# A change to a kernel

A Trainium2 kernel in raw Bass. Each change is traced through the code before it is run; then its result is given, and at the end why.

## The inputs

From the reference program:

~~~python
D_MODEL = 1024
BATCH = 1
SEQ = 256
DEPTH = 1
N_MIXERS = 2
RMS_EPS = 1e-6
GN_EPS = 1e-6
NEG_INF = -1e30
NSA_HEADS = 16
NSA_HEAD_DIM = 64
NSA_KV_GROUPS = 4
NSA_Q_PER_GROUP = NSA_HEADS // NSA_KV_GROUPS
NSA_WIDTH = NSA_HEADS * NSA_HEAD_DIM
NSA_KV_WIDTH = NSA_KV_GROUPS * NSA_HEAD_DIM
CMP_BLOCK = 32
CMP_STRIDE = 16
CMP_HIDDEN = 256
SLC_BLOCK = 64
SLC_TOPN = 16
SLC_Q_BLOCK = 32
WIN_SIZE = 512
WIN_Q_BLOCK = 128
FORCED_SCORE = 1e3
NSA_PROJ = NSA_WIDTH + 6 * NSA_KV_WIDTH + 3 * NSA_HEADS + 3 * NSA_WIDTH
REL_BUCKETS = 32
REL_MAX_DIST = 128
RET_HEADS = 4
RET_QK_DIM = 256
RET_V_DIM = 512
RET_QK_WIDTH = RET_HEADS * RET_QK_DIM
RET_WIDTH = RET_HEADS * RET_V_DIM
RET_CHUNK = 128
ROPE_BASE = 10000.0
RET_PROJ = 2 * RET_QK_WIDTH + 2 * RET_WIDTH
DEPTH_2 = 2
D_MIX = D_MODEL
SB_WIDTH = D_MIX // 2
CONV_WIDTH = D_MIX - SB_WIDTH
SB_HEAD_DIM = 64
SB_HEADS = SB_WIDTH // SB_HEAD_DIM
CONV_K = 3
Q_BLOCK = 128
D_FF = 7 * D_MODEL // 2
N_EXPERTS = 8
TOP_K = 2
def setup_inputs(seed=0):
    out = dict(first_inputs(seed))
    for name, value in second_inputs(seed + 1).items():
        if name != "x":
            out[name + "_2"] = value
    return out
def setup_inputs(seed=0):
    import zlib
    import numpy as np
    out = dict(_drawn_inputs(seed))
    spreads = {}
    factors = {'q_norm_g_2': 5.585,
     'k_norm_g_2': 4.736,
     'conv_b_2': 3.216,
     'attn_out_g_2': 2.892,
     'ple_norm_g_2': 81.075,
     'conv_out_g_2': 3.533,
     'ffn_norm_g_2': 4.069}
    for name, (base, spread) in spreads.items():
        noise = np.random.default_rng([zlib.crc32(name.encode()), seed]).standard_normal(out[name].shape)
        drawn = base * np.exp(spread * noise) if base else spread * noise
        out[name] = __import__('jax').numpy.asarray(drawn.astype(out[name].dtype))
    for name, factor in factors.items():
        out[name] = (out[name] * factor).astype(out[name].dtype)
    return out
~~~

## The kernel

This version passes the check below. Parts that the changes do not touch are left out, as marked.

~~~python
from contextlib import ExitStack
import numpy as np
import concourse.bass as bass
from concourse import mybir
F32 = mybir.dt.float32
F32R = mybir.dt.float32r
I32 = mybir.dt.int32
U32 = mybir.dt.uint32
ALU = mybir.AluOpType
ACT = mybir.ActivationFunctionType
AX = mybir.AxisListType.X
P = 128
S = 256
NT = S // P
D = 1024
KD = D // P
NB = 512
KU = 4
NH, DH, NG = 16, 64, 4
RG = NH // NG
KV0, G0, Z0 = NH * DH, NH * DH + 6 * NG * DH, NH * DH + 6 * NG * DH + 3 * NH
# ... lines 22 to 27 stand in the diff
LREV = 384
SHIFTS = 3
SH = 8
FF = 3584
# ... lines 32 to 35 left out
SPL = 3
AHEAD = SPL - 1
UNITS_ROUND = 2 * NFB * 2 + FF // (KU * P) * 2
# ... lines 39 to 50 left out
def weight_units():
    def block(m, c0, n=NB, kt=KD):
        return [(m, k, min(KU, kt - k), c0, n) for k in range(0, kt, KU)]
    def ffn(w1, w3, w2):
        out = []
        for b in range(NFB):
            out += block(w1, b * NB) + block(w3, b * NB)
        for k in range(0, FF // P, KU):
# ... lines 59 to 69 stand in the diff
    def mix(i):
        out = []
        for b in range(6):
            out += block(("w_in_2", i), b * NB)
        return out + [(("w_o_2", i), k, KU, c, NB) for k in (KU, 0) for c in (0, NB)]
    def ple(i):
        gate = [block(("ple_gate_w_2", i), c) for c in (0, NB)]
        proj = [block(("ple_proj_w_2", i), c, kt=2) for c in (0, NB)]
        return sum(proj + gate if i else [gate[0], proj[0], gate[1], proj[1]], [])
    before = nsa + mix(0) + ffn("dense_w1_2", "dense_w3_2", "dense_w2_2") + ple(0) + mix(1)
# ... lines 80 to 86 stand in the diff
        at += n
    out["ple1"] = out["ffn1"]
    return out
def build(nc, t, out):
# ... lines 91 to 97 stand in the diff
        nblk += n
# ... lines 99 to 109 stand in the diff
    last_ple_end = [1, 2, 4, 6]
    for j in range(4):
        block_end[B["ple0"] + j] = U["ple0"] + ple_end[j]
    before, per_round, after = weight_units()
    assert len(before) == U["ffn1"] and len(per_round) == UNITS_ROUND
    with ExitStack() as ctx:
        def sb(name, shape, dt=F32, scope=ctx):
            return scope.enter_context(nc.sbuf_tensor(name, shape, dt))
        def fill(name, used, scope=ctx):
# ... lines 119 to 123 left out
        whi = sb("whi", [P, SPL, KU * NB], F32R)
        wlo = sb("wlo", [P, SPL, KU * NB], F32R)
# ... lines 126 to 128 left out
        xh, xl = xx[:, :, 0, :], xx[:, :, 1, :]
# ... lines 130 to 134 left out
        ident, ntri, nones, negm, stri, ones, place_ = (part("square")[:, i * P:(i + 1) * P] for i in range(7))
# ... lines 136 to 142 left out
        st = sb("st", [P, 64])
        epst = sb("epst", [P, 1])
        nround = sb("nround", [1, 1], I32)
        fill("common_end", 256 + 32 + 32)
# ... lines 147 to 155 stand in the diff
            vs = sb("vs", [P, 2, NT, NG * DH], scope=nsa)
            cbias = sb("cbias", [P, NT, NH, NC_], scope=nsa)
            cmpw = sb("cmpw", [P, CB + 6 * DH], scope=nsa)
            pos2 = cmpw[:, 0:CB].rearrange("p (a m) -> p a m", a=2)
            w2k = cmpw[:, CB:CB + 4 * DH].rearrange("p (j s d) -> p j s d", j=2, s=2)
            w2v = cmpw[:, CB + 4 * DH:].rearrange("p (j d) -> p j d", j=2)
            kcT = sb("kcT", [P, NG * NC_], scope=nsa)
            gate = sb("gate", [P, NT, 3 * NH], scope=nsa)
            cst = sb("cst", [P, 3, NT * NH], scope=nsa)
            grow = sb("grow", [P, NT, NH], scope=nsa)
            ast_ = sb("ast", [P, 16, 3, RG], scope=nsa)
            fill("nsa_end", 4 * (NT * NH * NC_ + CB + 6 * DH + NG * NC_ + NT * 3 * NH + 3 * NT * NH + NT * NH
                                 + 16 * 3 * RG) + 16, scope=nsa)
            with ExitStack() as early:
                with ExitStack() as a:
                    oh = sb("oh", [SHIFTS * (NBUCK + 1), 512 + LREV + SHIFTS * NH], scope=a)
# ... lines 172 to 186 stand in the diff
                ob = sb("ob", [P, NT, D], scope=late)
                sg = sb("sg", [P, 2, RG, S], scope=late)
                pT = sb("pT", [P, 2, RG, NT, P], scope=late)
                zt = sb("zt", [P, NT, NB], scope=late)
# ... lines 191 to 249 left out
        ps = ctx.enter_context(nc.psum_tensor("ps", [P, 8, NB], F32))
# ... lines 251 to 254 left out
        def sem(name, each_round=0):
            per[name] = each_round
            return ctx.enter_context(nc.semaphore(name))
        unit_loaded = [sem(f"unit_loaded{s}", 16 * UNITS_ROUND // RAW) for s in range(RAW)]
        high_done, low_done, half_used = (sem(n, 2 * UNITS_ROUND) for n in ("high_done", "low_done", "half_used"))
        banks_free = [sem(f"banks_free{i}", BLOCKS_ROUND // 2) for i in range(2)]
# ... lines 261 to 299 left out
        q_turned = sem("q_turned")
# ... lines 301 to 327 left out
        window_high = sem("window_high")
        hc_turned = sem("hc_turned")
        rev_stored = sem("rev_stored")
        kcvc_product = sem("kcvc_product")
        cmp_scores = sem("cmp_scores")
# ... lines 333 to 341 left out
        z_done = sem("z_done")
# ... lines 343 to 366 left out
        con_loaded = sem("con_loaded")
        cmp_loaded = sem("cmp_loaded")
        oh_loaded = sem("oh_loaded")
        rev_ready = sem("rev_ready")
        xl_done = sem("xl_done")
        qT_done = sem("qT_done")
# ... lines 373 to 378 stand in the diff
        pT_done = sem("pT_done")
        yl_done = sem("yl_done")
        qk_normed = sem("qk_normed")
# ... lines 382 to 387 left out
        class Prog:
# ... lines 389 to 393 left out
            def through(self, b):
                end = block_end[b] if not (self.post and b >= B["ple1"]) else U["ple1"] + last_ple_end[b - B["ple1"]]
                return self.at(half_used, 2 * end)
            def freed(self, b):
                count = len([x for x in range(b % 2, b + 1, 2) if x not in z_blocks])
# ... lines 399 to 404 stand in the diff
        def dense_out(T, half):
            return ps[:, 2 * half + T, :]
        spread_place = ps[:, pair(B["ffn0"] + 1), 0:S]
# ... lines 408 to 422 left out
        def factor(T):
            return st[:, 8 + T:9 + T]
# ... lines 425 to 433 left out
        def _(sp):
# ... lines 435 to 440 left out
            def load(u, unit, e=None):
                n = unit[2] * unit[4]
                s = u % RAW
                if u >= RAW:
                    sp.wait_ge(low_done, g.at(low_done, 2 * (u - RAW + 1)))
                src = t["w_moe"][bass.ds(e, 1), u - U["ffn1"], :, 0:n].rearrange("a p n -> p (a n)") \
                    if e is not None else t["w_fixed"][u if not g.post else u - U["ple1"] + len(before), :, 0:n]
                sp.dma_start(raw[:, s, 0:n], src).then_inc(unit_loaded[s], 16)
# ... lines 449 to 496 left out
        @block_.gpsimd
        def _(pool):
            def small(semaphore, dst, src):
# ... lines 500 to 505 stand in the diff
            pool.wait_ge(rev_ready, 1)
            pool.dma_start(bias_dram, revb[:].unsqueeze(1).broadcast_to([NH, P, LREV])).then_inc(rev_stored, 16)
            pool.wait_ge(rev_stored, 16)
            pool.wait_ge(window_low, 1)
            pool.dma_start(bias[:], bass.AP(tensor=bias_dram.tensor, offset=P - 1,
                                            ap=[[LREV - 1, P], [P * LREV, NH], [1, S]])).then_inc(bias_loaded, 16)
            pool.wait_ge(o_evac, 1)
            small(postg_loaded, postg[:], t["post_norm_gain"][0:1].broadcast_to([P, D]))
            for i in range(2):
                pool.wait_ge(mixl_done, 2 * i + 2)
                small(p_loaded, pt_in[:], t["pt"][i])
                if i == 0:
# ... lines 518 to 520 left out
                    pool.dma_start(tokens_dram.rearrange("a p d -> p a d"),
                                   zeros[:].unsqueeze(1).broadcast_to([P, 2 * NE + 1, D])).then_inc(rows_cleared, 16)
# ... lines 523 to 553 left out
            pool.tensor_tensor(h[:], h[:], y_low[:], ALU.add).then_inc(low_added, 1)
# ... lines 555 to 559 left out
        def _(act):
            g = Prog()
            def step(ins):
                g.n += 1
                ins.then_inc(act_step, 1)
                act.wait_ge(act_step, g.n)
            AC = nc.scalar.activation
            def split_to(u, then=None):
                while g.split <= u:
                    v = g.split
                    n = unit_columns(v, g.post)
                    act.wait_ge(unit_loaded[v % RAW], g.at(unit_loaded[v % RAW], 16 * (v // RAW + 1)))
                    for half in range(2):
                        if v >= SPL:
                            last = half if unit_columns(v - SPL, g.post) == n else 1
                            act.wait_ge(half_used, g.at(half_used, 2 * (v - SPL) + last + 1))
                        c = slice(half * n // 2, (half + 1) * n // 2)
                        if then and half and v == u:
                            then()
                        AC(whi[:, v % SPL, c], raw[:, v % RAW, c], ACT.Copy).then_inc(high_done, 1)
                    g.split += 1
# ... lines 581 to 600 left out
            def start_router(u):
# ... lines 602 to 605 left out
                AC(p_high_1[:], pt_in[:], ACT.Copy).then_inc(ph_done, 1)
                split_to(u + 1)
                for half in range(2):
                    b = B["o1"] + 2 + half
                    c = slice(half * NB, (half + 1) * NB)
                    for T in range(NT):
                        if half and T == 0:
                            act.wait_ge(h_row, 1)
                        else:
                            act.wait_ge(banks_free[b % 2], g.freed(b))
# ... lines 616 to 641 left out
            def flat(x):
                return x.rearrange("p a n -> p (a n)")
            def evac(b, dst, src=None, func=ACT.Copy):
                act.wait_ge(half_used, g.through(b))
                AC(dst, both(b) if src is None else src, func).then_inc(banks_free[b % 2], 1)
            def evac_scaled(b, k, dst, n=NB, func=ACT.Copy):
                act.wait_ge(half_used, g.through(b))
                act.wait_ge(factor_done, k + 1)
                for T in range(NT):
                    ins = AC(dst[:, T], ps[:, pair(b) + T, 0:n], func, scale=factor(T))
                ins.then_inc(banks_free[b % 2], 1)
            act.wait_ge(first_gain_loaded, 16)
            for half in range(2):
                act.wait_ge(xt_loaded[half], 16)
                for q in range(2):
                    for j in tiles(half, q):
# ... lines 658 to 670 stand in the diff
            for T in range(NT):
                for s in range(2):
# ... lines 673 to 685 stand in the diff
                    for s in range(2):
                        AC(kd[:, i, T, :, s, :], ps[:, pair(b) + T, 0:NG * DH].rearrange("p (g d) -> p g d", d=DH),
# ... lines 688 to 717 stand in the diff
            def att(i):
                if 1 <= i < 16:
                    k = i - 1
# ... lines 721 to 724 left out
                    src = ps[:, 4 + 2 * (k % 2):6 + 2 * (k % 2), :].rearrange(
                        "p b (r t n) -> p (b r) t n", r=2, t=NT)
                    AC(pT[:, k % 2, :, 0:T + 1, :], src[:, :, 0:T + 1, :], ACT.Copy).then_inc(pT_done, 1)
# ... lines 728 to 754 left out
            for i in range(2):
# ... lines 756 to 762 left out
                act.wait_ge(half_used, g.through(b))
# ... lines 764 to 774 left out
            def copy_part(b, dst, free, n):
                act.wait_ge(half_used, g.through(b))
# ... lines 777 to 797 left out
            def expert(last_extra):
                ub, bb, fb = U["ffn1"], B["ffn1"], NFB
                def turn(f):
                    act.wait_ge(hidden_turned, g.at(hidden_turned, f + 1))
                    AC(mTh[:, f * KU:(f + 1) * KU, :], ps[:, 6 + f % 2, :].rearrange("p (k n) -> p k n", k=KU),
                       ACT.Copy).then_inc(hidden_high, 1)
# ... lines 804 to 822 left out
            def mix(i):
# ... lines 824 to 886 left out
                for j in range(2):
                    ins = AC(xh[:, mix_tile(2 + j), :].rearrange("p (t n) -> p t n", t=NT), pv_place(j), ACT.Copy,
                             scale=ogain[:, i, 2 + j:3 + j])
# ... lines 890 to 950 left out
        def _(dve):
            g = Prog()
            def step(ins):
                g.n += 1
                ins.then_inc(dve_step, 1)
                dve.wait_ge(dve_step, g.n)
            V = nc.vector
            def split_to(u):
                while g.split <= u:
                    v = g.split
                    n = unit_columns(v, g.post)
                    for half in range(2):
                        dve.wait_ge(high_done, g.at(high_done, 2 * v + half + 1))
                        c = slice(half * n // 2, (half + 1) * n // 2)
                        V.tensor_tensor(wlo[:, v % SPL, c], raw[:, v % RAW, c], whi[:, v % SPL, c].bitcast(F32),
                                        ALU.subtract).then_inc(low_done, 1)
                    g.split += 1
            def split_half():
                v, half = g.split, g.half
                c = slice(half * KU * NB // 2, (half + 1) * KU * NB // 2)
                dve.wait_ge(high_done, 2 * v + half + 1)
                V.tensor_tensor(wlo[:, v % SPL, c], raw[:, v % RAW, c], whi[:, v % SPL, c].bitcast(F32),
                                ALU.subtract).then_inc(low_done, 1)
                g.split, g.half = v + half, 1 - half
            def invert_root(k):
                dve.wait_ge(root_done, k + 1)
                V.reciprocal(st[:, 8:10], st[:, 2:4]).then_inc(factor_done, 1)
# ... lines 978 to 990 left out
            for half in range(2):
                for q in range(2):
                    dve.wait_ge(xh_done, normed(0, half, q))
                    for j in tiles(half, q):
                        ins = V.scalar_tensor_tensor(out=xl[:, j, :], in0=xt[:, j, :], scalar=gains[:, 0, j:j + 1],
# ... lines 996 to 1012 stand in the diff
                    q = slice(s * DH, (s + 1) * DH)
                    src = ps[q, 4 + 2 * kv:6 + 2 * kv, :].rearrange("p b n -> p (b n)")
# ... lines 1015 to 1032 stand in the diff
                    ins = V.tensor_copy(
                        hcR[:, half, j, :].rearrange("p (g r c) -> p g r c", g=2, r=RG),
# ... lines 1035 to 1050 stand in the diff
                    ps[:, 4 + j, 0:NT * 8 * NC_].rearrange("p (t i c) -> p t i c", t=NT, i=8),
                    cbias[:].rearrange("p t (i j) c -> p j t i c", j=2)[:, j], ALU.add)
            step(ins)
            lcv = lc[:].rearrange("p t h c -> p (t h) c")
            step(V.tensor_reduce(cst[:, 0, :], lcv, AX, ALU.max))
# ... lines 1056 to 1062 stand in the diff
            step(V.reciprocal(cst[:, 2, :], cst[:, 1, :]))
# ... lines 1064 to 1074 stand in the diff
                        src.rearrange("p (h d) -> p h d", d=DH),
# ... lines 1076 to 1082 stand in the diff
                    T, half = (i // 2) % 2, (i // 4) % 2
                    grp = 2 * half + i % 2
                    nk = (T + 1) * P
                    dve.wait_ge(scores_done, i + 1)
# ... lines 1087 to 1102 left out
                if i >= 2 and (i - 2) % 2:
# ... lines 1104 to 1114 left out
                    V.tensor_tensor(
                        ob[:, T, half * NB:(half + 1) * NB].rearrange("p (h d) -> p h d", d=DH),
                        ps[:, 2 + (k // 2) % 2, :].rearrange("p (h d) -> p h d", d=DH),
                        gs.unsqueeze(2).broadcast_to([P, 8, DH]), ALU.mult).then_inc(o_evac, 1)
            def z_product(n):
                br, half = n // 2, n % 2
                dve.wait_ge(z_done, n + 1)
                dve.wait_ge(o_evac, max(1, 2 * (n - 1) + 1))
                c = slice(half * NB, (half + 1) * NB)
                if br == 0:
                    V.tensor_tensor(y[:, :, c], zt[:], ob[:, :, c], ALU.mult).then_inc(z_used, 1)
                else:
                    step(V.tensor_tensor(ob[:, :, c], zt[:], ob[:, :, c], ALU.mult))
                    V.tensor_tensor(y[:, :, c], y[:, :, c], ob[:, :, c], ALU.add).then_inc(z_used, 1)
                dve.wait_ge(z_used, n + 1)
            def y_low_part(half):
                dve.wait_ge(yh_done, half + 1)
                V.tensor_tensor(xl[:, half * KU:(half + 1) * KU, :],
                                ps[:, 4 + 2 * half:6 + 2 * half, :].rearrange("p b (k n) -> p (b k) n", n=S),
                                xh[:, half * KU:(half + 1) * KU, :].bitcast(F32),
# ... lines 1135 to 1141 stand in the diff
                elif kind == "y":
                    z_product(i)
                elif kind == "z" and i < 23:
# ... lines 1145 to 1152 left out
            for i in range(2):
# ... lines 1154 to 1156 left out
                dve.wait_ge(half_used, g.through(b))
# ... lines 1158 to 1162 left out
                if i == 0:
                    dve.wait_ge(post_squares, 2)
                    V.tensor_scalar(st[:, 4:6], st[:, 4:6], 1.0 / D, EPS, ALU.mult, ALU.add).then_inc(post_summed, 1)
            dve.wait_ge(post_product, 2)
            for b in (B["nsa_out"], B["nsa_out"] + 1):
                dve.wait_ge(banks_free[b % 2], g.freed(b))
# ... lines 1169 to 1177 left out
            def dense():
                ub, bb = U["ffn0"], B["ffn0"]
                cols = dense_cols.unsqueeze(1).broadcast_to([P, 4, S])
# ... lines 1181 to 1185 left out
                def low(f):
                    dve.wait_ge(hidden_high, f + 1)
                    V.tensor_tensor(hTl[:, f * KU:(f + 1) * KU, :], hidden,
                                    hTh[:, f * KU:(f + 1) * KU, :].bitcast(F32), ALU.subtract).then_inc(hidden_low, 1)
                for f in range(NFB):
# ... lines 1191 to 1194 left out
                    dve.wait_ge(half_used, g.through(b))
# ... lines 1196 to 1200 left out
                    dve.wait_ge(banks_free[b % 2], g.freed(b))
                    V.tensor_tensor(gate_, gate_, cols, ALU.mult).then_inc(gate_scaled, 1)
# ... lines 1203 to 1207 left out
                    dve.wait_ge(half_used, g.through(b))
# ... lines 1209 to 1226 left out
            def expert(extra):
                ub, bb = U["ffn1"], B["ffn1"]
                def turn(f):
                    dve.wait_ge(hidden_high, g.at(hidden_high, NFB + f + 1))
                    k = slice(f * KU, (f + 1) * KU)
                    V.tensor_tensor(mTl[:, k, :], ps[:, 6 + f % 2, :].rearrange("p (k n) -> p k n", k=KU),
                                    mTh[:, k, :].bitcast(F32), ALU.subtract).then_inc(hidden_low, 1)
# ... lines 1234 to 1526 left out
        def _(pe):
            g = Prog()
            mm = nc.tensor.matmul
            def turn(dst, src, idn=None):
                return nc.tensor.transpose(dst, src, ident if idn is None else idn)
            def split_view(u, nk, n):
                s = u % SPL
                return (whi[:, s, 0:nk * n].rearrange("p (k n) -> p k n", k=nk),
                        wlo[:, s, 0:nk * n].rearrange("p (k n) -> p k n", k=nk))
            def products(u, nk, n, hi, lo, k0, outs, first, last, middle=None, halves=(0, 1), norm=None):
                wh, wl = split_view(u, nk, n)
                for half in halves:
                    if half and middle:
                        middle()
                    ks = range(half * nk // 2, (half + 1) * nk // 2)
# ... lines 1542 to 1565 left out
                    pe.wait_ge(low_done, g.at(low_done, 2 * u + half + 1))
# ... lines 1567 to 1569 left out
                    ins.then_inc(half_used, 1)
            def tile_of(x):
                return lambda k, T: x[:, k, T * P:(T + 1) * P]
            def block(u, b, hi, lo, kt=KD, n=NB, nt=NT, units=None, norm=None, between=None):
                bank = pair(b)
                outs = [ps[:, bank + T, 0:n] for T in range(nt)]
                start_block(b)
                ku = units or KU
                nu = -(-kt // ku)
                for i in range(nu):
                    if i and between:
                        between()
                    products(u + i, min(ku, kt - i * ku), n, hi, lo, i * ku, outs, i == 0, i == nu - 1,
                             (lambda: turn_rows(norm, 1)) if norm and i == 0 else None, norm=norm)
            def start_block(b):
                back = b - 2 if b - 2 not in z_blocks else B["z"] - (2 if (b - B["z"]) % 2 == 0 else 1)
                if back >= 0:
                    pe.wait_ge(banks_free[back % 2], g.freed(back))
# ... lines 1588 to 1593 left out
            def turn_rows(k, half):
                if k in (2, 5):
# ... lines 1596 to 1598 left out
                    else:
                        pe.wait_ge(banks_free[b % 2], g.freed(b))
# ... lines 1601 to 1611 left out
                for j, T in pairs:
                    if (k, half, j, T) == (5, 1, KU, 1):
                        pe.wait_ge(banks_free[b % 2], g.freed(b))
# ... lines 1615 to 1622 left out
            for T in range(NT):
                for c in range(0, NC_, SHIFTS):
                    i0 = 256 + P * T - CS * c - (CB - 1)
                    o = (T * NC_ + c) * NH
                    ins = mm(ps[:, 5, o:o + SHIFTS * NH], oh[:, i0:i0 + P], tabx[:], start=True, stop=True)
# ... lines 1628 to 1638 stand in the diff
                               kc2[:, T, a].rearrange("p s d -> p (s d)"))
            ins.then_inc(kc_turned, 1)
            block(U["q"] + 2, B["q"] + 1, *X)
            block(U["kv_s"], B["kv_s"], *X)
            pe.wait_ge(banks_free[(B["q"]) % 2], g.freed(B["q"]))
# ... lines 1644 to 1651 stand in the diff
            for i in range(2):
                for a in range(NG):
                    for T in range(NT):
# ... lines 1655 to 1715 stand in the diff
                    k = i - 2
# ... lines 1717 to 1722 stand in the diff
                        o = ps[:, 2 + (k // 2) % 2, (k % 2) * RG * DH + r * DH:(k % 2) * RG * DH + (r + 1) * DH]
                        rr = (r % 2) * 2 + r // 2
                        for kt in range(T + 1):
# ... lines 1726 to 1764 left out
            for k in range(2):
                for i in range(2):
                    if k == 0:
                        if i == 0:
                            pe.wait_ge(z_done, 6)
# ... lines 1770 to 1775 left out
            def unit_T(u, b, v, norm=None):
                if v == 0:
                    start_block(b)
                wh, wl = split_view(u, KU, NB)
                for half in range(2):
                    if norm is not None and v == 0 and half:
                        turn_rows(norm, 1)
                    ks = range(half * KU // 2, (half + 1) * KU // 2)
                    pe.wait_ge(high_done, g.at(high_done, 2 * u + half + 1))
# ... lines 1785 to 1823 left out
            def wide_unit(u, b, v):
                if v == 0:
                    start_block(b)
                wh, wl = split_view(u, KU, NB)
                for half in range(2):
                    ks = range(half * KU // 2, (half + 1) * KU // 2)
# ... lines 1830 to 2004 left out
            def last_ple():
# ... lines 2006 to 2016 left out
                for T in range(NT):
                    o, rows = ps[:, pair(b) + T, :], slice(T * P, (T + 1) * P)
                    for u in (ub + 4, ub + 5):
                        wh, wl = split_view(u, KU, NB)
                        pe.wait_ge(high_done, g.at(high_done, 2 * u + 2))
# ... lines 2022 to 2025 left out
                        pe.wait_ge(low_done, g.at(low_done, 2 * u + 2))
# ... lines 2027 to 2035 left out
            pe.wait_ge(high_done, 2 * U["ffn1"] + 2)
# ... lines 2037 to 2048 left out
            pe.wait_ge(banks_free[(B["o1"] + 2) % 2], g.freed(B["o1"] + 2))
            pe.wait_ge(banks_free[(B["o1"] + 3) % 2], g.freed(B["o1"] + 3))
# ... lines 2051 to 2080 left out
            g.r = rounds
            g.post = True
            last_ple()
# ... lines 2084 to 2089 stand in the diff
        if _slot % 4 == 3:
            NSA_ORDER.append(("s", 2 + _slot // 4))
        NSA_ORDER.append(("z", 8 + _slot))
# ... lines 2093 to 2120 left out
    before, per_round, after = weight_units()
# ... lines 2122 to 2130 left out
def packed_cmp(given):
    pos = [given[n][0].reshape(CB // 2, 2 * DH).T for n in ("nsa_cmp_k_pos", "nsa_cmp_v_pos")]
    w2k = given["nsa_cmp_k_w2"][0].reshape(2, P, DH)
    w2v = given["nsa_cmp_v_w2"][0].reshape(2, P, DH)
# ... lines 2135 to 2198 left out
~~~

## The check

Each version is built for the chip and then run in the instruction-level simulator with its race detector on. The run must end, and the outputs must be finite and agree with the reference within bounds. A version can fail by a data race, a semaphore race, a deadlock, NaN or inf, wrong values, a read of memory that it has not written, or a refusal by the build. The simulator fills memory that was never written with NaN and refuses most reads of bytes that still belong to an earlier tile.

## Change 1, to the kernel above

~~~diff
--- before.py
+++ after.py
@@ -22,6 +22,7 @@
 CB, CS = 32, 16
 NC_ = (S - CB) // CS + 1
 HC = 256
+CW = 64
 NBUCK, MAXD = 32, 128
 SC = DH ** -0.5
 MASKED = -1e30 / SC
@@ -59,11 +60,12 @@
             out += [(w2, k, KU, 0, NB), (w2, k, KU, NB, NB)]
         return out
     nsa = block("nsa_w_in", KV0)
+    nsa += [("nsa_w_in", 0, KD, G0, 3 * NH)]
     nsa += block("nsa_w_in", 0) + block("nsa_w_in", NB)
-    nsa += block("nsa_w_in", KV0 + NB) + block("nsa_w_in", KV0 + 2 * NB)
-    nsa += [("nsa_w_in", 0, KD, G0, 3 * NH)]
-    nsa += [("nsa_cmp_k_w1", 0, 8, 0, HC), ("nsa_cmp_k_w1", 8, 8, 0, HC)]
-    nsa += [("nsa_cmp_v_w1", 0, 8, 0, HC), ("nsa_cmp_v_w1", 8, 8, 0, HC)]
+    nsa += block("nsa_w_in", KV0 + NB)
+    window, compress = block("nsa_w_in", KV0 + 2 * NB), [(m, k, 8, 0, HC) for m in ("nsa_cmp_k_w1", "nsa_cmp_v_w1")
+                                                         for k in (0, 8)]
+    nsa += [window[0], compress[0], window[1]] + compress[1:]
     for b in range(6):
         nsa += block("nsa_w_in", Z0 + b * NB)
     nsa += [("nsa_w_out", k, KU, c, NB) for k in (0, KU) for c in (0, NB)]
@@ -80,7 +82,7 @@
     return before, ffn("moe_w1_2", "moe_w3_2", "moe_w2_2"), ple(1)
 def first_unit_of():
     at, out = 0, {}
-    for name, n in (("kv_c", 2), ("q", 4), ("kv_s", 2), ("kv_w", 2), ("gate", 1), ("cmp", 4), ("z", 12),
+    for name, n in (("kv_c", 2), ("gate", 1), ("q", 4), ("kv_s", 2), ("kv_w_cmp", 6), ("z", 12),
                     ("nsa_out", 4), ("in0", 12), ("o0", 4), ("ffn0", UNITS_ROUND), ("ple0", 6), ("in1", 12),
                     ("o1", 4), ("ffn1", UNITS_ROUND)):
         out[name] = at
@@ -91,7 +93,7 @@
     U = first_unit_of()
     B = {}
     nblk = 0
-    for name, n in (("kv_c", 1), ("q", 2), ("kv_s", 1), ("kv_w", 1), ("gate", 1), ("cmp", 2), ("z", 6),
+    for name, n in (("kv_c", 1), ("q", 2), ("kv_s", 1), ("kv_w", 1), ("cmp", 1), ("z", 6),
                     ("nsa_out", 2), ("in0", 6), ("o0", 4), ("ffn0", BLOCKS_ROUND), ("ple0", 4),
                     ("in1", 6), ("o1", 4), ("ffn1", BLOCKS_ROUND)):
         B[name] = nblk
@@ -99,11 +101,14 @@
     z_blocks = range(B["z"], B["z"] + 6)
     B["ple1"] = B["ffn1"]
     block_end = {}
-    for name, n, units in (("kv_c", 1, 2), ("q", 2, 2), ("kv_s", 1, 2), ("kv_w", 1, 2), ("gate", 1, 1),
-                           ("cmp", 2, 2), ("z", 6, 2), ("nsa_out", 2, 2), ("in0", 6, 2), ("o0", 4, 1),
+    for name, n, units in (("kv_c", 1, 2), ("q", 2, 2), ("kv_s", 1, 2), ("z", 6, 2), ("nsa_out", 2, 2), ("in0", 6, 2), ("o0", 4, 1),
                            ("ffn0", BLOCKS_ROUND, 2), ("in1", 6, 2), ("o1", 4, 1), ("ffn1", BLOCKS_ROUND, 2)):
         for j in range(n):
             block_end[B[name] + j] = U[name] + (j + 1) * units
+    kv_w_units = (U["kv_w_cmp"], U["kv_w_cmp"] + 2)
+    cmp_units = (U["kv_w_cmp"] + 1, U["kv_w_cmp"] + 3, U["kv_w_cmp"] + 4, U["kv_w_cmp"] + 5)
+    block_end[B["kv_w"]] = kv_w_units[1] + 1
+    block_end[B["cmp"]] = cmp_units[3] + 1
     for j in range(2):
         block_end[B["nsa_out"] + j] = U["nsa_out"] + 3 + j
     ple_end = [2, 3, 5, 6]
@@ -147,9 +152,7 @@
         with ExitStack() as nsa:
             with ExitStack() as a:
                 kc2 = sb("kc2", [P, NT, 2 * NG, 2, DH], scope=a)
-                XW = 2 * (CB // 2) * NG * NC_
-                XT = XW + P - NG * NC_
-                xw = sb("xw", [P, XT], scope=a)
+                xw = sb("xw", [P, CB, CW], scope=a)
             bias = sb("bias", [P, NH, S], scope=nsa)
             qT = sb("qT", [P, NH // 2, S], scope=nsa)
             kT = sb("kT", [P, 2, NG, S], scope=nsa)
@@ -172,15 +175,16 @@
                     tabx = oh[:, 512 + LREV:]
                     revb = sb("revb", [NH, LREV], scope=a)
                     kd = sb("kd", [P, 2, NT, NG, 2, DH], scope=a)
-                    xwh = sb("xwh", [P, XT], F32R, scope=a)
-                    xwl = sb("xwl", [P, XT], F32R, scope=a)
+                    xwc = sb("xwc", [P, CB, 2 * CW], F32R, scope=a)
                 with ExitStack() as a:
-                    hc = sb("hc", [NG * NC_, 2, HC], scope=a)
+                    hc = sb("hc", [P, 2, HC], scope=a)
                     hcT = sb("hcT", [P, 2, 2, NG * NC_], scope=a)
                     hcR = sb("hcR", [P, 2, 2, 8 * NC_], scope=a)
                     vcb = sb("vcb", [8 * NC_, 2, 8, DH], scope=a)
                     lcT = sb("lcT", [8 * NC_, 2 * NT, P], scope=a)
                     lc = sb("lc", [P, NT, NH, NC_], scope=a)
+            gateT = hc[0:3 * NH, 0, :]
+            fold = cst[:].rearrange("p a n -> p (a n)")[:, 0:NG * NC_]
             y = tok
             xt = tok[:].rearrange("p t (k n) -> p (t k) n", n=S)
             with ExitStack() as late:
@@ -373,6 +377,12 @@
         window_low = sem("window_low")
         kT_done = sem("kT_done")
         hcT_done = sem("hcT_done")
+        hcT_made = sem("hcT_made")
+        fold_set = sem("fold_set")
+        gate_pad_set = sem("gate_pad_set")
+        gate_turned = sem("gate_turned")
+        gate_copied = sem("gate_copied")
+        gate_ready = sem("gate_ready")
         kcT_done = sem("kcT_done")
         lcT_done = sem("lcT_done")
         vcb_done = sem("vcb_done")
@@ -399,6 +409,10 @@
                 return self.at(banks_free[b % 2], count)
         def pair(b):
             return 2 * (b % 2)
+        def cmp_out_bank(a):
+            return (4, 5, 7, 6)[a]
+        def z_bank(n):
+            return 2 if n == 1 else 0
         dense_diag, dense_cols = tok[:, 0, 0:S], tok[:, 0, S:2 * S]
         def wide(b):
             return 4 * ((b - B["ffn0"]) % 2)
@@ -500,6 +514,8 @@
                 pool.dma_start(dst, src).then_inc(semaphore, 16)
             small(oh_loaded, oh[:], t["c_onehot"])
             pool.memset(epst[:], EPS).then_inc(eps_set, 1)
+            pool.memset(whi[:, U["gate"] % SPL, KD * 3 * NH:KD * 3 * NH + P - 3 * NH].bitcast(F32), 0.0).then_inc(gate_pad_set, 1)
+            pool.memset(wlo[:, U["gate"] % SPL, KD * 3 * NH:KD * 3 * NH + P - 3 * NH].bitcast(F32), 0.0).then_inc(gate_pad_set, 1)
             pool.wait_ge(unit_loaded[1], 16)
             small(con_loaded, con[:, FIRST:], t["small"][:, FIRST:])
             small(cmp_loaded, cmpw[:], t["c_cmp"])
@@ -658,13 +674,13 @@
                         ins = AC(xh[:, j, :], xt[:, j, :], ACT.Copy, scale=gains[:, 0, j:j + 1])
                     ins.then_inc(xh_done, 1)
                 split_to(half)
-            split_to(U["q"])
+            split_to(U["gate"])
             act.wait_ge(eps_set, 1)
             act.wait_ge(x_loaded, 16)
             root(0)
             act.wait_ge(tab_product, 1)
             AC(revb[:], ps[0:NH, 4, 0:LREV], ACT.Copy).then_inc(rev_ready, 1)
-            split_to(U["q"] + 1)
+            split_to(U["q"])
             b = B["kv_c"]
             act.wait_ge(half_used, g.through(b))
             act.wait_ge(factor_done, 1)
@@ -673,13 +689,17 @@
                     ins = AC(kc2[:, T, :, s, :], ps[:, pair(b) + T, :].rearrange("p (g d) -> p g d", d=DH), ACT.Copy,
                              scale=factor(T))
             ins.then_inc(banks_free[b % 2], 1)
+            split_to(U["q"] + 2)
+            act.wait_ge(gate_turned, 1)
+            for T in range(NT):
+                ins = AC(gate[:, T], ps[:, 7, T * 3 * NH:(T + 1) * 3 * NH], ACT.Sigmoid, scale=factor(T))
+            ins.then_inc(gate_ready, 1)
             for i in range(2):
                 split_to(U["q"] + 2 * i + 3)
                 evac_scaled(B["q"] + i, 0, tok[:, :, i * NB:(i + 1) * NB])
             act.wait_ge(windows_done, 1)
-            AC(xwh[:], xw[:], ACT.Copy).then_inc(window_high, 1)
-            for i in range(2):
-                split_to(U["kv_s"] + 2 * i + 3)
+            AC(xwc[:, :, 0:CW], xw[:], ACT.Copy).then_inc(window_high, 1)
+            def evac_kv(i):
                 b = B["kv_s"] + i
                 act.wait_ge(half_used, g.through(b))
                 for T in range(NT):
@@ -688,30 +708,31 @@
                            ACT.Copy, scale=factor(T))
                     ins = AC(vs[:, i, T, :], ps[:, pair(b) + T, NG * DH:NB], ACT.Copy, scale=factor(T))
                 ins.then_inc(banks_free[b % 2], 1)
-                if i == 0:
-                    act.wait_ge(q_turned, 1)
-                    AC(flat(qT[:]), flat(ps[:, 4:8, :]), ACT.Copy).then_inc(qT_done, 1)
-            split_to(U["gate"] + 2)
-            b = B["gate"]
-            evac_scaled(b, 0, gate, 3 * NH, ACT.Sigmoid)
+            split_to(cmp_units[0])
+            evac_kv(0)
+            act.wait_ge(q_turned, 1)
+            AC(flat(qT[:]), flat(ps[:, 4:8, :]), ACT.Copy).then_inc(qT_done, 1)
+            split_to(cmp_units[3])
+            evac_kv(1)
+            split_to(U["z"])
+            AC(st[:, 60:61], epst[:, 0:1], ACT.Silu)
+            evac(B["cmp"], hc[:], ps[:, pair(B["cmp"]):pair(B["cmp"]) + 2, 0:HC])
+            act.wait_ge(hc_turned, 1)
+            AC(hcT[:].rearrange("p a j n -> p (a j n)"), ps[:, 2, 0:4 * NG * NC_], ACT.Silu).then_inc(hcT_made, 1)
             act.wait_ge(k_turned, 1)
             AC(kT[:].rearrange("p a g n -> p (a g n)"), flat(ps[:, 4:8, :]), ACT.Copy).then_inc(kT_done, 1)
-            for kv in range(2):
-                split_to(U["cmp"] + 2 * kv + 3)
-                b = B["cmp"] + kv
-                evac(b, hc[:, kv, :], ps[0:NG * NC_, pair(b), 0:HC], ACT.Silu)
-            split_to(U["z"] + 2)
+            split_to(U["z"] + 3)
             act.wait_ge(cmp_logits, 1)
             AC(lc[:], lc[:], ACT.Exp, scale=SC).then_inc(cmp_exp, 1)
-            split_to(U["z"] + 3)
             def z_silu(n):
                 b = B["z"] + n
                 act.wait_ge(half_used, g.through(b))
                 if n:
                     act.wait_ge(z_used, n)
                 for T in range(NT):
-                    ins = AC(zt[:, T, :], ps[:, T, :], ACT.Silu, scale=factor(T))
+                    ins = AC(zt[:, T, :], ps[:, z_bank(n) + T, :], ACT.Silu, scale=factor(T))
                 ins.then_inc(z_done, 1)
+            split_to(U["z"] + 4)
             z_silu(0)
             split_to(U["z"] + 5)
             z_silu(1)
@@ -996,17 +1017,21 @@
                                                      in1=xh[:, j, :].bitcast(F32), op0=ALU.mult, op1=ALU.subtract)
                     ins.then_inc(xl_done, 1)
                 split_to(half)
+            split_to(U["gate"])
+            invert_root(0)
             split_to(U["q"])
-            invert_root(0)
-            split_to(U["q"] + 1)
             dve.wait_ge(tab_product, 2)
             V.tensor_copy(cbias[:].rearrange("p t h c -> p t c h"),
                           ps[:, 5, 0:NT * NC_ * NH].rearrange("p (t c h) -> p t c h", t=NT, c=NC_))\
                 .then_inc(cbias_done, 1)
             dve.wait_ge(cbias_done, 1)
-            split_to(U["q"] + 5)
-            V.memset(xw[:, XW:XT], 0.0)
+            dve.wait_ge(half_used, 2 * (U["gate"] + 1))
+            V.tensor_copy(gateT, ps[0:3 * NH, 6, 0:S]).then_inc(gate_copied, 1)
+            split_to(U["kv_s"] + 1)
+            V.memset(xw[:, :, NG * NC_:CW], 0.0)
             dve.wait_ge(kc_turned, 1)
+            dve.wait_ge(con_loaded, 16)
+            V.tensor_tensor(fold, ident[:, 0:NG * NC_], ident[:, CW:CW + NG * NC_], ALU.add).then_inc(fold_set, 1)
             dve.wait_ge(cmp_loaded, 16)
             for kv in range(2):
                 for s in range(2):
@@ -1015,18 +1040,17 @@
                     src = src.rearrange("p (g c m s) -> p s m g c", g=NG, m=CS // 2, s=2)
                     for half in range(2):
                         ins = V.tensor_tensor(
-                            xw[q, 0:XW].rearrange("p (v m g c) -> p v m g c", v=2, m=CB // 2, g=NG)
-                            [:, kv, 8 * half:8 * half + 8],
+                            xw[q, kv * CB // 2 + 8 * half:kv * CB // 2 + 8 * half + 8, 0:NG * NC_]
+                            .rearrange("p m (g c) -> p m g c", g=NG),
                             src[:, s, :, :, half:half + NC_],
                             pos2[q, kv, 8 * half:8 * half + 8].unsqueeze(2).unsqueeze(3)
                             .broadcast_to([DH, 8, NG, NC_]), ALU.add)
             ins.then_inc(windows_done, 1)
             dve.wait_ge(window_high, 1)
-            V.tensor_tensor(xwl[:], xw[:], xwh[:].bitcast(F32), ALU.subtract).then_inc(window_low, 1)
-            split_to(U["kv_w"] + 3)
-            split_to(U["cmp"] + 3 + 2)
-            dve.wait_ge(hc_turned, 1)
-            step(V.tensor_copy(hcT[:].rearrange("p a j n -> p (a j n)"), ps[:, 4, 0:4 * NG * NC_]))
+            V.tensor_tensor(xwc[:, :, CW:2 * CW], xw[:], xwc[:, :, 0:CW].bitcast(F32), ALU.subtract)\
+                .then_inc(window_low, 1)
+            split_to(U["z"])
+            dve.wait_ge(hcT_made, 1)
             dve.wait_ge(rev_stored, 16)
             for half in range(2):
                 for j in range(2):
@@ -1035,16 +1059,16 @@
                         hcT[:, 1, j, 2 * half * NC_:(2 * half + 2) * NC_].rearrange("p (g c) -> p g c", g=2)
                         .unsqueeze(2).broadcast_to([P, 2, RG, NC_]))
             ins.then_inc(hcT_done, 1)
-            split_to(U["z"] + 2)
             dve.wait_ge(kcvc_product, 1)
-            V.tensor_copy(kcT[:], ps[:, 5, 0:NG * NC_]).then_inc(kcT_done, 1)
+            V.tensor_copy(kcT[:], ps[:, 3, 0:NG * NC_]).then_inc(kcT_done, 1)
             for half in range(2):
                 ins = V.tensor_tensor(
-                    vcb[:, half], ps[0:8 * NC_, 6, half * DH:(half + 1) * DH].unsqueeze(1)
+                    vcb[:, half], ps[0:8 * NC_, 3, (half + 1) * DH:(half + 2) * DH].unsqueeze(1)
                     .broadcast_to([8 * NC_, 8, DH]),
                     bdiag[0:8 * NC_, :].unsqueeze(2).broadcast_to([8 * NC_, 8, DH]), ALU.mult)
             ins.then_inc(vcb_done, 1)
-            dve.wait_ge(cmp_scores, 1)
+            split_to(U["z"] + 3)
+            dve.wait_ge(cmp_scores, 2)
             for j in range(2):
                 ins = V.tensor_tensor(
                     lc[:].rearrange("p t (i j) c -> p j t i c", j=2)[:, j],
@@ -1056,7 +1080,6 @@
             step(V.tensor_scalar(cst[:, 0, :], cst[:, 0, :], MASKED / 16, None, ALU.max))
             V.tensor_tensor(lcv, lcv, cst[:, 0, :].unsqueeze(2).broadcast_to([P, NT * NH, NC_]), ALU.subtract)\
                 .then_inc(cmp_logits, 1)
-            split_to(U["z"] + 3)
             dve.wait_ge(cmp_exp, 1)
             step(V.tensor_reduce(cst[:, 1, :], lcv, AX, ALU.add))
             step(V.tensor_scalar(cst[:, 1, :], cst[:, 1, :], 1e-30, None, ALU.max))
@@ -1064,11 +1087,12 @@
             step(V.tensor_tensor(cst[:, 2, :].rearrange("p (t h) -> p t h", t=NT),
                                    cst[:, 2, :].rearrange("p (t h) -> p t h", t=NT), gate[:, :, 0:NH], ALU.mult))
             dve.wait_ge(lc_turned, 1)
-            V.tensor_copy(lcT[:], ps[0:8 * NC_, 4, :].rearrange("p (a n) -> p a n", n=P)).then_inc(lcT_done, 1)
+            V.tensor_copy(lcT[:], ps[0:8 * NC_, 6, :].rearrange("p (a n) -> p a n", n=P)).then_inc(lcT_done, 1)
+            split_to(U["z"] + 4)
             dve.wait_ge(cmp_out, 1)
             for half in range(2):
                 for T in range(NT):
-                    src = ps[:, [5, 6, 7, 2][half * 2 + T], :]
+                    src = ps[:, cmp_out_bank(half * 2 + T), :]
                     a0 = T * NH + half * 8
                     ins = V.tensor_tensor(
                         ob[:, T, half * NB:(half + 1) * NB].rearrange("p (h d) -> p h d", d=DH),
@@ -1076,7 +1100,6 @@
                         cst[:, 2, a0:a0 + 8].unsqueeze(2).broadcast_to([P, 8, DH]), ALU.mult)
             ins.then_inc(o_evac, 1)
             dve.wait_ge(o_evac, 1)
-            split_to(U["z"] + 4)
             dve.wait_ge(bias_loaded, 16)
             def att(i):
                 if i < 16:
@@ -1135,7 +1158,6 @@
                                 ALU.subtract).then_inc(yl_done, 1)
             z_product(0)
             split_to(U["z"] + 5)
-            z_product(1)
             for kind, i in NSA_ORDER:
                 if kind == "a":
                     att(i)
@@ -1628,11 +1650,29 @@
             ins.then_inc(tab_product, 1)
             X = (tile_of(xh), tile_of(xl))
             block(U["kv_c"], B["kv_c"], *X, norm=0)
-            block(U["q"], B["q"], *X)
+            wh, wl = (x[:, U["gate"] % SPL, :] for x in (whi, wlo))
+            pe.wait_ge(high_done, 2 * U["gate"] + 2)
+            pe.wait_ge(gate_pad_set, 2)
+            for k in range(KD):
+                cols = slice(k * 3 * NH, k * 3 * NH + P)
+                mm(ps[:, 6, 0:S], wh[:, cols], xh[:, k, :], start=k == 0, stop=False)
+                mm(ps[:, 6, 0:S], wh[:, cols], xl[:, k, :], start=False, stop=False)
+            pe.wait_ge(low_done, 2 * U["gate"] + 2)
+            for k in range(KD):
+                ins = mm(ps[:, 6, 0:S], wl[:, k * 3 * NH:k * 3 * NH + P], xh[:, k, :], start=False, stop=k == KD - 1)
+            ins.then_inc(half_used, 2)
+            def turn_gate():
+                pe.wait_ge(gate_copied, 1)
+                pe.wait_ge(con_loaded, 16)
+                for T in range(NT):
+                    ins = turn(ps[:, 7, T * 3 * NH:(T + 1) * 3 * NH], gateT[:, T * P:(T + 1) * P],
+                               ident[0:3 * NH, 0:3 * NH])
+                ins.then_inc(gate_turned, 1)
+            block(U["q"], B["q"], *X, between=turn_gate)
             pe.wait_ge(banks_free[(B["kv_c"]) % 2], g.freed(B["kv_c"]))
             pe.wait_ge(rev_ready, 1)
             pe.wait_ge(cbias_done, 1)
-            pe.wait_ge(con_loaded, 16)
+            pe.wait_ge(gate_ready, 1)
             for a in range(2 * NG):
                 for T in range(NT):
                     ins = turn(ps[:, 4 + a // 2, (a % 2) * S + T * P:(a % 2) * S + (T + 1) * P],
@@ -1644,8 +1684,29 @@
             pe.wait_ge(banks_free[(B["q"] + 1) % 2], g.freed(B["q"] + 1))
             pe.wait_ge(windows_done, 1)
             turn_all(tok).then_inc(q_turned, 1)
-            block(U["kv_w"], B["kv_w"], *X)
-            block(U["gate"], B["gate"], *X, n=3 * NH, units=KD)
+            def cmp_unit(n):
+                u, kv = cmp_units[n], n // 2
+                if n == 0:
+                    start_block(B["cmp"])
+                    pe.wait_ge(window_low, 1)
+                o = ps[:, pair(B["cmp"]) + kv, 0:HC]
+                wh, wl = split_view(u, 8, HC)
+                for half in range(2):
+                    ks = range(4 * half, 4 * half + 4)
+                    pe.wait_ge(high_done, 2 * u + half + 1)
+                    for k in ks:
+                        mm(o, xwc[:, 8 * n + k, :], wh[:, k, :], start=n % 2 == 0 and k == 0, stop=False)
+                    pe.wait_ge(low_done, 2 * u + half + 1)
+                    for k in ks:
+                        ins = mm(o, xwc[:, 8 * n + k, :], wl[:, k, :], start=False, stop=n % 2 == 1 and k == 7)
+                    ins.then_inc(half_used, 1)
+            b = B["kv_w"]
+            start_block(b)
+            for i in range(2):
+                products(kv_w_units[i], KU, NB, *X, i * KU, [ps[:, pair(b) + T, :] for T in range(NT)], i == 0, i == 1)
+                cmp_unit(i)
+            cmp_unit(2)
+            cmp_unit(3)
             pe.wait_ge(banks_free[(B["kv_s"]) % 2], g.freed(B["kv_s"]))
             pe.wait_ge(banks_free[(B["kv_w"]) % 2], g.freed(B["kv_w"]))
             pe.wait_ge(qT_done, 1)
@@ -1655,61 +1716,63 @@
                         ins = turn(ps[:, 4 + 2 * i + a // 2, (a % 2) * S + T * P:(a % 2) * S + (T + 1) * P],
                                    kd[:, i, T, a].rearrange("p s d -> p (s d)"))
             ins.then_inc(k_turned, 1)
-            pe.wait_ge(window_low, 1)
-            for kv in range(2):
-                def window(x, kv=kv):
-                    return lambda k, T: x[:, (kv * CB // 2 + k) * NG * NC_:(kv * CB // 2 + k) * NG * NC_ + P]
-                block(U["cmp"] + 2 * kv, B["cmp"] + kv, window(xwh), window(xwl), kt=CB // 2, n=HC, nt=1, units=8)
             pe.wait_ge(banks_free[(B["cmp"]) % 2], g.freed(B["cmp"]))
-            pe.wait_ge(banks_free[(B["cmp"] + 1) % 2], g.freed(B["cmp"] + 1))
-            pe.wait_ge(kT_done, 1)
+            pe.wait_ge(fold_set, 1)
             for kv in range(2):
                 for j in range(2):
                     o = (kv * 2 + j) * NG * NC_
-                    ins = turn(ps[:, 4, o:o + NG * NC_], hc[:, kv, j * P:(j + 1) * P],
-                               ident[0:NG * NC_, 0:NG * NC_])
+                    ins = mm(ps[:, 2, o:o + NG * NC_], hc[:, kv, j * P:(j + 1) * P], fold, start=True, stop=True)
             ins.then_inc(hc_turned, 1)
             def z_half(i):
-                if i % 4 == 0 and i:
-                    pe.wait_ge(z_done, i // 4)
+                n = i // 4
+                if i == 4:
+                    pe.wait_ge(kcT_done, 1)
+                    pe.wait_ge(vcb_done, 1)
+                elif i % 4 == 0 and i:
+                    pe.wait_ge(z_done, 1 if n == 2 else n)
                 u = i // 2
-                products(U["z"] + u, KU, NB, *X, (u % 2) * KU, [ps[:, T, :] for T in range(NT)], u % 2 == 0,
-                         u % 2 == 1, halves=(i % 2,))
-            z_half(0)
-            pe.wait_ge(hcT_done, 1)
-            for j in range(2):
-                mm(ps[:, 5, 0:NG * NC_], w2k[:, j].rearrange("p s d -> p (s d)"), hcT[:, 0, j, :],
-                   start=j == 0, stop=j == 1)
-            for half in range(2):
-                for j in range(2):
-                    ins = mm(ps[0:8 * NC_, 6, half * DH:(half + 1) * DH], hcR[:, half, j, :], w2v[:, j, :],
-                             start=j == 0, stop=j == 1)
-            ins.then_inc(kcvc_product, 1)
-            pe.wait_ge(kcT_done, 1)
-            for T in range(NT):
+                products(U["z"] + u, KU, NB, *X, (u % 2) * KU, [ps[:, z_bank(n) + T, :] for T in range(NT)],
+                         u % 2 == 0, u % 2 == 1, halves=(i % 2,))
+            def compressed_scores(T):
                 for hh in range(NH):
                     q = slice((hh % 2) * DH, (hh % 2 + 1) * DH)
                     o = (T * 8 + hh // 2) * NC_
                     ins = mm(ps[:, 4 + hh % 2, o:o + NC_], qT[q, hh // 2, T * P:(T + 1) * P],
                              kcT[q, (hh // RG) * NC_:(hh // RG + 1) * NC_], start=True, stop=True)
-            ins.then_inc(cmp_scores, 1)
-            for i in (1, 2, 3):
-                z_half(i)
+                ins.then_inc(cmp_scores, 1)
+            z_half(0)
+            pe.wait_ge(hcT_done, 1)
+            for j in range(2):
+                mm(ps[:, 3, 0:NG * NC_], w2k[:, j].rearrange("p s d -> p (s d)"), hcT[:, 0, j, :],
+                   start=j == 0, stop=j == 1)
+            for half in range(2):
+                for j in range(2):
+                    ins = mm(ps[0:8 * NC_, 3, (half + 1) * DH:(half + 2) * DH], hcR[:, half, j, :], w2v[:, j, :],
+                             start=j == 0, stop=j == 1)
+            ins.then_inc(kcvc_product, 1)
+            z_half(1)
+            pe.wait_ge(kT_done, 1)
+            pe.wait_ge(kcT_done, 1)
+            compressed_scores(0)
+            z_half(2)
+            compressed_scores(1)
+            z_half(3)
+            z_half(4)
             pe.wait_ge(cmp_exp, 1)
             for half in range(2):
                 for T in range(NT):
                     a = half * 2 + T
-                    ins = turn(ps[0:8 * NC_, 4, a * P:(a + 1) * P],
+                    ins = turn(ps[0:8 * NC_, 6, a * P:(a + 1) * P],
                                lc[:, T, half * 8:half * 8 + 8, :].rearrange("p h c -> p (h c)"))
             ins.then_inc(lc_turned, 1)
-            z_half(4)
+            z_half(5)
             pe.wait_ge(lcT_done, 1)
             pe.wait_ge(vcb_done, 1)
             for a in range(4):
-                ins = mm(ps[:, [5, 6, 7, 2][a], :], lcT[:, a, :], vcb[:, a // 2].rearrange("p h d -> p (h d)"),
+                ins = mm(ps[:, cmp_out_bank(a), :], lcT[:, a, :], vcb[:, a // 2].rearrange("p h d -> p (h d)"),
                          start=True, stop=True)
             ins.then_inc(cmp_out, 1)
-            for i in (5, 6, 7):
+            for i in (6, 7):
                 z_half(i)
             def att(i):
                 if i >= 2:
@@ -1717,6 +1780,8 @@
                     T, half, br = (k // 2) % 2, (k // 4) % 2, k // 8
                     grp = 2 * half + k % 2
                     pe.wait_ge(pT_done, k + 1)
+                    if k == 0:
+                        pe.wait_ge(z_done, 2)
                     if k % 2 == 0:
                         pe.wait_ge(o_evac, max(1, k // 2))
                     for r in range(RG):
@@ -2084,6 +2149,8 @@
 NSA_ORDER = []
 for _slot in range(18):
     NSA_ORDER.append(("a", _slot))
+    if _slot == 0:
+        NSA_ORDER.append(("y", 1))
     if _slot % 4 == 1 and _slot > 1:
         NSA_ORDER.append(("y", 2 + (_slot - 5) // 4))
     if _slot < 16:
~~~

### Trace

**Step 1. The hunks in order.**
- Constants: `CW = 64`. With S=256, NC_ = 15 and NG*NC_ = 60.
- `weight_units`, `first_unit_of`, `B`, `block_end`: gate moves to unit 2, and the window and compress units interleave. U: kv_c 0, gate 2, q 3, kv_s 7, kv_w_cmp 9, z 15. B: kv_c 0, q 1-2, kv_s 3, kv_w 4, cmp 5, z 6-11, nsa_out 12.
- Buffers: `xw` [P,32,64], `xwc` [P,32,128], `hc` on 128 partitions, and aliases `gateT` (in hc) and `fold` (in cst).
- Six new semaphores; `cmp_out_bank` (4,5,7,6); `z_bank` 2 for n=1, else 0.
- Pool: two zero memsets behind the gate weights.
- Act: sigmoid from bank 7, `evac_kv`, a Silu into `st[:, 60:61]`, one cmp evacuation, Silu into hcT, later splits.
- DVE: gateT copy, fold, window layout, bank 3 reads, moved splits; z_product(1) moves into the loop.
- PE: gate product in bank 6, `turn_gate`, `cmp_unit`, fold product in bank 2, scores in two parts, new z banks.
- NSA_ORDER: ("y",1) after slot 0.

**Step 2. Unit and block numbers.** The list gives kv_c 0-1, gate 2, q 3-6, kv_s 7-8, window 9, compress 10, window 11, compress 12-14, z from 15. `kv_w_units` = (9, 11) and `cmp_units` = (10, 12, 13, 14), matching. Blocks before z fall from 8 to 6, so parities stay. For nsa_out b=12, b-2=10 is a z block, so back = 4 (kv_w, even); b=13 gives 5 (cmp, odd). freed(5) counts 1, 3, 5 = 3; Act increments that semaphore in q0, kv_s and cmp. The numbers agree.

**Step 3. Does the padding cover the gate's stationary reads?** `cols = slice(k * 3 * NH, k * 3 * NH + P)`; k=0 reads 0..127, k=3 reads 144..271, k=7 reads 336..463. Unit 2 fills 0..383 of slot 2, and the memsets fill 384..463 of whi and wlo. PE has `pe.wait_ge(gate_pad_set, 2)`. Rows 48 and up of bank 6 are junk, but DVE copies only `ps[0:3 * NH, 6, 0:S]`. Unit 5 is the next writer of slot 2; its column count differs from 384, so Act waits for half_used 2*2+1+1 = 6, reached only by `ins.then_inc(half_used, 2)`. The memsets write an F32 view that PE reads as F32R; zero is exact, and the Trainium skill does not say whether a builder inspects that view. The skill overview says compute semaphores increment by 1, while this line adds 2; no printed line refuses it, so both remain build risks.

**Step 4. Gate path and its aliases.** `gateT` lies over the start of `oh`. DVE writes it after tab_product 2 and half_used 6; the Trainium skill's TensorE page says matmuls end in program order, so the reads of oh are over. PE waits gate_copied and transposes [48,128] into [128,48] at bank 7 columns 0 and 48. Act waits gate_turned, and factor(T) is ready through factor_done 1. PE waits `gate_ready` before kc2 fills banks 4-7.

Cycle? Act needs split 5 before gate_turned: that needs half_used 6, hence low_done 6, which DVE gives in `split_to(U["gate"])`. DVE then needs high of unit 3, which Act gives before kv_c. PE turns after unit 3. None waits backward.

**Step 5. Bytes of xw and xwc.** kc2 is 8192 bytes and xw 32*64*4 = 8192; the sum 16384 equals bias, so nothing spills into qT. Pool's bias load waits window_low, which follows all reads of kc2 and xw. xwc is 16384 bytes against two of 7952, 480 more, in a scope whose region the late buffers reuse; the whole total cannot be formed. oh 0-3776, revb to 5312, kd to 13504, xwc to 29888. Over them: hc 0-2048, hcT to 3008, hcR to 4928 (revb guarded by rev_stored), vcb to 9024, lcT and lc to 12992 (kd guarded through k_turned before kcvc_product and cmp_scores). zt, at 24576, overlays xwc; z_silu(0) waits half_used 34, past the last cmp product at 30.

**Step 6. Window contents.** For kv=1, half=1 the output is xw rows 24..31, columns 0..59, shape [64,8,4,15], equal to the source slice and broadcast. The memset fills 60..63. Act writes xwc columns 0..63, DVE 64..127, so every stationary column is written.

**Step 7. Does the combined product give the same hidden values?** Rows 0-59 hold high-part sums, rows 64-123 low-part sums, each over both weight parts. `fold` = ident[0:60] + ident[64:124] adds row n and row 64+n. hc stays linear (evac uses Copy), and Silu follows on bank 2. fold occupies cst, whose next write follows `cmp_scores` 2, later on PE. kv=0 accumulates in bank 2 and kv=1 in bank 3, window in 0 and 1; each start flag falls only at n=0 or n=2, k=0. The zero-region rule of the PSUM page is therefore not touched.

**Step 8. Progress through units 9-15.** Act: split 10, kv_s evacuation, qT, split 14, kv_w evacuation at half_used 24, split 15, cmp evacuation at 30. DVE writes window_low, then splits to 15. Unit 14 needs half_used 24 (unit 11), unit 15 needs 26 (unit 12); PE reaches both without anything later from Act. No cycle.

**Step 9. Banks 2-7 after that.** PE waits freed(cmp) before bank 2. hcT_done follows DVE's wait on hcT_made, so bank 2 has been read. kcT uses bank 3 columns 0-59 and vcb columns 64-191, matching `(half + 1) * DH`. z_half(4) enters banks 2-3 only after kcT_done and vcb_done. Scores use 4 and 5 after kT_done; DVE waits for both increments. lc turns into bank 6, copied before a=3 writes it; a=2 uses 7. Odd and even heads use different row tiles but different banks, closing the collision question.

**Step 10. The z pipeline and the order.** z_half(1) completes unit 15, giving 32 for Act's unit 18. z_half(2) needs DVE split 16, now after vcb and before the wait on cmp_scores, so scores(1) is reachable. z_silu(0) waits 34 on banks 0-1; z_silu(1) waits 38 and z_used 1. z_half(8), unit 19, waits z_done 1, correct because n=1 left banks 0-1 alone; n=3 waits 3. The first attention product into bank 2 has `pe.wait_ge(z_done, 2)`. DVE reaches z_product(1) after att(0), before ("s",2) needs z_used 2. Act's and PE's loop dispatch and the first score wait in att are left out.

**Step 11. The scratch Silu.** epst is set before the eps_set wait; `st[:, 60:61]` has no other printed user.

**Step 12. Weighing.** No printed line gives a fault. The riskiest new access is z block 1 entering banks 2 and 3, closed by the waits on kcT_done and vcb_done and by `pe.wait_ge(z_done, 2)`. What remains is the F32 view of the padding, the increment of 2, and the unprinted attention lines. The forecast is a pass.

Verdict before the run: it passes the check (chance of passing: 72 in 100).

### Result

The version passed the check. It also gave the right result on a Trainium2 chip.

## Why change 1 passed

A near version read memory that it had not written, or went out of bounds:

~~~text
RuntimeError: Attempt to read data for sbuf tensor whi (id: 8) accessed memory that's partially uninitialized
~~~

From that version to this one:

~~~diff
--- before.py
+++ after.py
@@ -380,4 +380,5 @@
         hcT_made = sem("hcT_made")
         fold_set = sem("fold_set")
+        gate_pad_set = sem("gate_pad_set")
         gate_turned = sem("gate_turned")
         gate_copied = sem("gate_copied")
@@ -514,4 +515,6 @@
             small(oh_loaded, oh[:], t["c_onehot"])
             pool.memset(epst[:], EPS).then_inc(eps_set, 1)
+            pool.memset(whi[:, U["gate"] % SPL, KD * 3 * NH:KD * 3 * NH + P - 3 * NH].bitcast(F32), 0.0).then_inc(gate_pad_set, 1)
+            pool.memset(wlo[:, U["gate"] % SPL, KD * 3 * NH:KD * 3 * NH + P - 3 * NH].bitcast(F32), 0.0).then_inc(gate_pad_set, 1)
             pool.wait_ge(unit_loaded[1], 16)
             small(con_loaded, con[:, FIRST:], t["small"][:, FIRST:])
@@ -1650,4 +1653,5 @@
             wh, wl = (x[:, U["gate"] % SPL, :] for x in (whi, wlo))
             pe.wait_ge(high_done, 2 * U["gate"] + 2)
+            pe.wait_ge(gate_pad_set, 2)
             for k in range(KD):
                 cols = slice(k * 3 * NH, k * 3 * NH + P)
~~~

The weakest place is the widened stationary read of the gate. `U["gate"]` is 2 and `SPL` is 3, so the unit sits in slot 2, as its first user, and fills columns 0 to 383 (8 × 48). `cols = slice(k * 3 * NH, k * 3 * NH + P)` takes 128 columns: k=6 reads 288 to 415 and k=7 reads 336 to 463. The columns from 384 on would have no writer.

The two Pool memsets cover `KD * 3 * NH` to `KD * 3 * NH + P - 3 * NH`, exactly 384 to 463, in `whi` and `wlo`, and `pe.wait_ge(gate_pad_set, 2)` puts them before the products.

The near version differs in exactly the semaphore, the memsets and that wait, and its message names `whi` as "partially uninitialized". The failing read is likely the k=6 product, the first to pass column 383; the message names no instruction. The rule that memory must be written before it is read comes from the check and the message.

Extra stationary columns only make output rows 48 to 127, and `V.tensor_copy(gateT, ps[0:3 * NH, 6, 0:S])` drops those. The near version on a chip was not run. Unit 5, the next writer of slot 2, waits for `half_used` 6, which the gate's `ins.then_inc(half_used, 2)` completes.

The trace in hindsight. Step 3 decided the case: it counted 384 to 463 as the padding, found k=7 reading to 463, and closed the read with `pe.wait_ge(gate_pad_set, 2)`; the near version failed without those lines. Step 12 ranked z block 1 in banks 2 and 3 as the riskiest access, while the near run points at the padding of step 3.

The result settles the doubts left in steps 3 and 12: the F32 view of the zeros and the increment of 2 were accepted by build and simulator, and the chip gave the right result. Step 5 could not form the space total; the build fits. Step 10 rested partly on left-out loop dispatch and the first score wait in `att`, and the run ended.

To carry over. When a matmul's stationary slice is widened past its unit's own columns, count the last column read for the last few k, and find the write and the wait that cover the excess in both the high and the low buffer, even where the resulting rows are dropped.
